# FFN schedule: one plain pair per layer instead of two, new part boundaries, and new pacing of the background right-factor generator

A Trainium2 kernel in Tile, reviewed for correctness before it was run.

## The reference

~~~python
import math
import jax, jax.numpy as jnp
from jax import lax
import numpy as np
D_MODEL = 1024
BATCH = 1
SEQ = 512
DEPTH = 2
N_A_LAYERS = DEPTH // 2
N_B_LAYERS = DEPTH - N_A_LAYERS
CONV_WIDTH = 31
HEAD_DIM = 64
N_HEADS = D_MODEL // HEAD_DIM
N_KV_HEADS = N_HEADS // 4
GROUP = N_HEADS // N_KV_HEADS
WINDOW = 128
BLOCK = 128
N_BUCKETS = 32
MAX_DISTANCE = 128
D_FF = -(-8 * D_MODEL // (3 * 256)) * 256
EPS = 1e-6
NEG_INF = -1e30
kernel_name = "yoco_conformer_swa_sink_hybrid"
def rmsnorm(x, g):
    xf = x.astype(jnp.float32)
    xf = xf * lax.rsqrt(jnp.mean(xf * xf, axis=-1, keepdims=True) + EPS)
    return (xf * g.astype(jnp.float32)).astype(x.dtype)
def layernorm(x, g, b):
    xf = x.astype(jnp.float32)
    mu = jnp.mean(xf, axis=-1, keepdims=True)
    var = jnp.mean(jnp.square(xf - mu), axis=-1, keepdims=True)
    y = (xf - mu) * lax.rsqrt(var + EPS) * g.astype(jnp.float32) + b.astype(jnp.float32)
    return y.astype(x.dtype)
def swiglu_ffn(x, w_up, w_down):
    gate, up = jnp.split(x @ w_up, 2, axis=-1)
    return (jax.nn.silu(gate) * up) @ w_down
def conformer_conv(x, w_pw1, b_pw1, w_dw, b_dw, ln_g, ln_b, w_pw2, b_pw2):
    a = jax.nn.glu(x @ w_pw1 + b_pw1, axis=-1)
    y = lax.conv_general_dilated(
        a, w_dw[:, None, :].astype(a.dtype), window_strides=(1,),
        padding=((CONV_WIDTH - 1, 0),),
        dimension_numbers=('NWC', 'WIO', 'NWC'),
        feature_group_count=D_MODEL) + b_dw
    y = jax.nn.silu(layernorm(y, ln_g, ln_b))
    return y @ w_pw2 + b_pw2
def t5_causal_bucket(dist):
    max_exact = N_BUCKETS // 2
    d = jnp.maximum(dist, 0)
    log_ratio = jnp.log(jnp.maximum(d, 1).astype(jnp.float32) / max_exact) / math.log(MAX_DISTANCE / max_exact)
    large = max_exact + (log_ratio * (N_BUCKETS - max_exact)).astype(jnp.int32)
    large = jnp.minimum(large, N_BUCKETS - 1)
    return jnp.where(d < max_exact, d, large)
def banded_sink_attention(q, k, v, sinks, rel_bias):
    B, S = q.shape[0], q.shape[1]
    nb = S // BLOCK
    qb = q.reshape(B, nb, BLOCK, N_KV_HEADS, GROUP, HEAD_DIM)
    kb = k.reshape(B, nb, BLOCK, N_KV_HEADS, HEAD_DIM)
    vb = v.reshape(B, nb, BLOCK, N_KV_HEADS, HEAD_DIM)
    pad = ((0, 0), (1, 0), (0, 0), (0, 0), (0, 0))
    k_band = jnp.concatenate([jnp.pad(kb, pad)[:, :-1], kb], axis=2)
    v_band = jnp.concatenate([jnp.pad(vb, pad)[:, :-1], vb], axis=2)
    s = jnp.einsum('bnqhgd,bnkhd->bnhgqk', qb, k_band,
                   preferred_element_type=jnp.float32) * (HEAD_DIM ** -0.5)
    qi = jnp.arange(BLOCK, dtype=jnp.int32)
    kj = jnp.arange(2 * BLOCK, dtype=jnp.int32)
    dist = qi[:, None] + BLOCK - kj[None, :]
    in_window = (dist >= 0) & (dist < WINDOW)
    bias = rel_bias.astype(jnp.float32)[t5_causal_bucket(dist)]
    bias = jnp.transpose(bias, (2, 0, 1)).reshape(N_KV_HEADS, GROUP, BLOCK, 2 * BLOCK)
    key_pos = (jnp.arange(nb, dtype=jnp.int32)[:, None] - 1) * BLOCK + kj[None, :]
    mask = in_window[None, :, :] & (key_pos >= 0)[:, None, :]
    s = jnp.where(mask[None, :, None, None], s + bias, NEG_INF)
    sink = sinks.astype(jnp.float32).reshape(N_KV_HEADS, GROUP, 1, 1)
    m = jnp.maximum(jnp.max(s, axis=-1, keepdims=True), sink)
    p = jnp.exp(s - m)
    probs = p / (jnp.sum(p, axis=-1, keepdims=True) + jnp.exp(sink - m))
    o = jnp.einsum('bnhgqk,bnkhd->bnqhgd', probs.astype(v.dtype), v_band)
    return o.reshape(B, S, N_HEADS * HEAD_DIM)
def setup_inputs(seed: int = 0) -> dict:
    key = jax.random.key(seed)
    ks = jax.random.split(key, 24)
    f32 = jnp.float32
    D, HD, KVD = D_MODEL, N_HEADS * HEAD_DIM, N_KV_HEADS * HEAD_DIM
    nrm = lambda k, shape, scale: jax.random.normal(k, shape, f32) * scale
    gain = lambda k, shape: 1.0 + 0.05 * jax.random.normal(k, shape, f32)
    return {
        "x": jax.random.normal(ks[0], (BATCH, SEQ, D), f32),
        "norm_mix": gain(ks[1], (DEPTH, D)),
        "norm_ffn": gain(ks[2], (DEPTH, D)),
        "conv_w_pw1": nrm(ks[3], (N_A_LAYERS, D, 2 * D), D ** -0.5),
        "conv_b_pw1": nrm(ks[4], (N_A_LAYERS, 2 * D), 0.02),
        "conv_w_dw": nrm(ks[5], (N_A_LAYERS, CONV_WIDTH, D), CONV_WIDTH ** -0.5),
        "conv_b_dw": nrm(ks[6], (N_A_LAYERS, D), 0.02),
        "conv_ln_g": gain(ks[7], (N_A_LAYERS, D)),
        "conv_ln_b": nrm(ks[8], (N_A_LAYERS, D), 0.02),
        "conv_w_pw2": nrm(ks[9], (N_A_LAYERS, D, D), D ** -0.5),
        "conv_b_pw2": nrm(ks[10], (N_A_LAYERS, D), 0.02),
        "norm_kv": gain(ks[11], (D,)),
        "w_kv": nrm(ks[12], (D, 2 * KVD), D ** -0.5),
        "w_q": nrm(ks[13], (N_B_LAYERS, D, HD), D ** -0.5),
        "w_o": nrm(ks[14], (N_B_LAYERS, HD, D), HD ** -0.5),
        "sinks": nrm(ks[15], (N_B_LAYERS, N_HEADS), 0.5),
        "rel_bias": nrm(ks[16], (N_BUCKETS, N_HEADS), 0.5),
        "ffn_w_up": nrm(ks[17], (DEPTH, D, 2 * D_FF), D ** -0.5),
        "ffn_w_down": nrm(ks[18], (DEPTH, D_FF, D), D_FF ** -0.5),
        "norm_final": gain(ks[19], (D,)),
    }
def reference(x, norm_mix, norm_ffn, conv_w_pw1, conv_b_pw1, conv_w_dw, conv_b_dw,
              conv_ln_g, conv_ln_b, conv_w_pw2, conv_b_pw2, norm_kv, w_kv, w_q, w_o,
              sinks, rel_bias, ffn_w_up, ffn_w_down, norm_final):
    B, S = x.shape[0], x.shape[1]
    h = x
    k_shared = v_shared = None
    for l in range(DEPTH):
        if l < N_A_LAYERS:
            i = l
            h = h + conformer_conv(rmsnorm(h, norm_mix[l]), conv_w_pw1[i], conv_b_pw1[i],
                                   conv_w_dw[i], conv_b_dw[i], conv_ln_g[i], conv_ln_b[i],
                                   conv_w_pw2[i], conv_b_pw2[i])
        else:
            if l == N_A_LAYERS:
                kv = rmsnorm(h, norm_kv) @ w_kv
                k_flat, v_flat = jnp.split(kv, 2, axis=-1)
                k_shared = k_flat.reshape(B, S, N_KV_HEADS, HEAD_DIM)
                v_shared = v_flat.reshape(B, S, N_KV_HEADS, HEAD_DIM)
            j = l - N_A_LAYERS
            q = (rmsnorm(h, norm_mix[l]) @ w_q[j]).reshape(B, S, N_HEADS, HEAD_DIM)
            attn = banded_sink_attention(q, k_shared, v_shared, sinks[j], rel_bias)
            h = h + attn @ w_o[j]
        h = h + swiglu_ffn(rmsnorm(h, norm_ffn[l]), ffn_w_up[l], ffn_w_down[l])
    return rmsnorm(h, norm_final)
_drawn_inputs = setup_inputs
def setup_inputs(seed=0):
    import zlib
    import numpy as np
    out = dict(_drawn_inputs(seed))
    spreads = {}
    factors = {'conv_b_pw1': 3.659, 'conv_ln_b': 4.162, 'norm_kv': 4.739, 'sinks': 8.0}
    for name, (base, spread) in spreads.items():
        noise = np.random.default_rng([zlib.crc32(name.encode()), seed]).standard_normal(out[name].shape)
        drawn = base * np.exp(spread * noise) if base else spread * noise
        out[name] = __import__('jax').numpy.asarray(drawn.astype(out[name].dtype))
    for name, factor in factors.items():
        out[name] = (out[name] * factor).astype(out[name].dtype)
    return out
~~~

## The kernel before

This version passed the check below.

Parts that the change does not touch are left out, as marked.

~~~python
from contextlib import ExitStack, nullcontext
import numpy as np
import concourse.bass as bass
import concourse.tile as tile
from concourse import mybir
from concourse.masks import make_identity
from concourse._compat import with_exitstack
F32 = mybir.dt.float32
F32R = mybir.dt.float32r
AF = mybir.ActivationFunctionType
ALU = mybir.AluOpType
PSUM = bass.MemoryType.PSUM
DRAM = bass.MemoryType.DRAM
P = 128
D = 1024
S = 512
FF = 2816
KT = D // P
FT = FF // P
TAPS = 31
PAD = TAPS - 1
NH = 16
HD = 64
NBLK = S // P
BAND = 2 * P
NBUCKET = 32
EPS = 1e-6
NEG = -1e30
N_WARM = 9
HALVES0 = ((0, 2), (2, 5), (5, 8), (8, 11))
HALVES1 = ((0, 2), (2, 6), (6, 9))
PLAIN = (2, 2)
LAST = (9, 11)
ROUNDS = (3, 4, 3, 4, 3, 4, 4, 5)
N_DIAG = (0, 0, 0, 0, 0, 0, 0, 4)
N_DVE = (9, 8, 9, 8, 9, 8, 8, 4)
ROUND_COLS = [4 * sum(ROUNDS[:ct]) for ct in range(KT + 1)]
Q_HEADS = [g * 8 + s * 4 + j for g in range(2) for j in range(4) for s in range(2)]
HEAD_COLS = np.concatenate([np.arange(h * HD, (h + 1) * HD) for h in Q_HEADS])
PARAM_COLS = {}
_c = 0
for _n, _k in (("mix0", 8), ("mix1", 8), ("ffn0", 8), ("ffn1", 8), ("b1", 16), ("bdw", 8),
               ("lng", 8), ("lnb", 8), ("b2", 8), ("kv", 8), ("fin", 8)):
    PARAM_COLS[_n] = _c
    _c += _k
NPARAM = _c
def chunk_plan():
    plan = []
    def pw1():
        plan.extend(("pw1", ct, half) for ct in range(KT) for half in range(2))
    def pw2():
        for g in range(2):
            for kp in range(KT // 2):
                plan.append(("pw2", kp, g))
    def ups(layer, lo, hi):
        for pair in range(lo, hi):
            if pair >= PLAIN[layer]:
                plan.extend(("prod", layer, pair, j) for j in range(7))
                continue
            for half in range(2):
                for which in range(2):
                    plan.append(("up", layer, pair, half, which))
    def ffn(layer, lo, hi):
        ups(layer, lo, hi)
        for g in range(2):
            for kp in range(lo, hi):
                plan.append(("down", layer, kp, g))
    pw1()
    pw2()
    for part in HALVES0:
        ffn(0, *part)
    for part in range(2):
        for half in range(2):
            plan.append(("kv", part, half))
    for quarter in range(4):
        for half in range(2):
            plan.append(("q", half, quarter))
    for part in range(2):
        for g in range(2):
            for kp in range(2):
                plan.append(("o", part * 2 + kp, g))
    for part in HALVES1:
        ffn(1, *part)
    ups(1, *LAST)
    for kp in range(*LAST):
        for g in range(2):
            plan.append(("down", 1, kp, g))
    return plan
PLAN = chunk_plan()
CHUNKS = [c for c in dict.fromkeys(PLAN) if c[0] != "prod"]
CHUNKS += [("up", layer, pair, half, which) for layer in range(2) for pair in range(PLAIN[layer], FT // 2)
           for which in range(2) for half in range(2)]
CHUNK_AT = {c: i for i, c in enumerate(CHUNKS)}
def lay_weights(w):
    out = np.empty((len(CHUNKS), P, 1024), np.float32)
    q = w["w_q"][0][:, HEAD_COLS]
    o = w["w_o"][0][HEAD_COLS, :]
    for i, c in enumerate(CHUNKS):
        if c[0] == "pw1":
            t = w["conv_w_pw1"][0].reshape(2, 4, P, 2, KT, P)[c[2], :, :, :, c[1]].reshape(4, P, 2 * P)
        elif c[0] in ("kv", "up", "q"):
            if c[0] == "q":
                src, half, col = q, c[1], c[2] * 256
            elif c[0] == "kv":
                src, half, col = w["w_kv"], c[2], c[1] * 256
            else:
                src, half, col = w["ffn_w_up"][c[1]], c[3], c[4] * FF + c[2] * 256
            t = src[half * 512:(half + 1) * 512, col:col + 256].reshape(4, P, 256)
        else:
            src = {"pw2": w["conv_w_pw2"][0], "o": o}.get(c[0])
            if src is None:
                src = w["ffn_w_down"][c[1]]
            kp, g = c[-2], c[-1]
            t = src[kp * 256:(kp + 1) * 256, g * 512:(g + 1) * 512].reshape(2, P, 512)
        out[i].reshape(P, t.shape[0], t.shape[2])[...] = t.transpose(1, 0, 2)
    return out
def lay_rounds(w):
    taps = w["conv_w_dw"][0].reshape(TAPS, KT, 4, 32)
    t = np.empty((4, 32, ROUND_COLS[-1]), np.float32)
    for ct, r in enumerate(ROUNDS):
        j = TAPS - N_DIAG[ct] - 4 * r
        part = taps[j:j + 4 * r, ct].reshape(r, 4, 4, 32)
        t[:, :, ROUND_COLS[ct]:ROUND_COLS[ct + 1]] = part.transpose(1, 3, 2, 0).reshape(4, 32, 4 * r)
    return t.reshape(P, -1)
def lay_params(w):
    vecs = {
        "mix0": w["norm_mix"][0], "mix1": w["norm_mix"][1],
        "ffn0": w["norm_ffn"][0], "ffn1": w["norm_ffn"][1],
        "b1": w["conv_b_pw1"][0], "bdw": w["conv_b_dw"][0],
        "lng": w["conv_ln_g"][0], "lnb": w["conv_ln_b"][0],
        "b2": w["conv_b_pw2"][0], "kv": w["norm_kv"], "fin": w["norm_final"],
    }
    return np.concatenate([vecs[n].reshape(-1, P) for n in PARAM_COLS]).T.copy()
def band_onehot():
    dist = np.arange(128)
    half = NBUCKET // 2
    ratio = np.log(np.maximum(dist, 1).astype(np.float32) / half) / np.float32(np.log(128 / half))
    large = np.minimum(half + (ratio * (NBUCKET - half)).astype(np.int32), NBUCKET - 1)
    bucket = np.where(dist < half, dist, large)
    t = np.zeros((NBUCKET + 1, 3 * P), np.float32)
    t[NBUCKET, :] = 1.0
    for j in range(128, 256):
        t[NBUCKET, j] = 0.0
        t[bucket[255 - j], j] = 1.0
    return t
@with_exitstack
def hybrid_trunk(ctx: ExitStack, tc: tile.TileContext, xT, W, prm_in, wdw_in, rnd_in, sinks, relb, onehot, fin, out):
    nc = tc.nc
    cpool = ctx.enter_context(tc.tile_pool(name="const", bufs=1))
    quads = ctx.enter_context(tc.tile_pool(name="quads", bufs=11))
    wpool = ctx.enter_context(tc.tile_pool(name="wts", bufs=4))
    tmp = ctx.enter_context(tc.tile_pool(name="tmp", bufs=5))
    small = ctx.enter_context(tc.tile_pool(name="small", bufs=4))
    ps = ctx.enter_context(tc.tile_pool(name="ps", bufs=8, space=PSUM))
    dpool = ctx.enter_context(tc.tile_pool(name="dram", bufs=1, space=DRAM))
    ctr = [0]
    def uid(s):
        ctr[0] += 1
        return f"{s}{ctr[0]}"
    def bank():
        return ps.tile([P, 512], F32, tag="bank", name=uid("bank"))
    def quad(dt=F32R):
        return quads.tile([P, 4, 512], dt, tag="quad", name=uid("quad"))
    def temp():
        return tmp.tile([P, 512], F32, tag="tmp", name=uid("tmp"))
    def f32(ap):
        return ap.bitcast(F32)
    stream = {"dma": 0, "split": 0, "use": 0}
    raws, splits = {}, {}
    str_pool = [None]
    DMA_AHEAD, SPLIT_AHEAD = 6, 3
    lo_engine = [nc.vector]
    split_limit, held = [2 * KT], [()]
    four = {}
    def load_block(i):
        _, layer, pair, j = PLAN[i]
        if j == 0:
            four[layer, pair] = str_pool[0].tile([P, 3, 1024], F32, tag="blocks", name=uid("blocks"))
        if j < 2:
            r = raws[i] = wpool.tile([P, 1024], F32, tag="raw", name=uid("raw"), bufs=4)
            nc.sync.dma_start(r, W[CHUNK_AT["up", layer, pair, j, 0]])
            nc.sync.dma_start(four[layer, pair][:, j], W[CHUNK_AT["up", layer, pair, j, 1]])
    def block(i):
        _, layer, pair, j = PLAN[i]
        b21, b22, s1 = (four[layer, pair][:, n] for n in range(3))
        a11, a12 = raws[i - j], raws.get(i - j + 1)
        if j == 0:
            return a11
        if j == 1:
            nc.vector.tensor_add(s1, b21, b22)
            nc.vector.tensor_add(b21, a11, b21)
            return a12
        if j == 2:
            nc.vector.tensor_add(a11, s1, a11)
            nc.vector.tensor_add(a12, a12, a11)
            return a11
        if j == 6:
            raws.pop(i - 6), raws.pop(i - 5)
        return (s1, b21, a12, b22)[j - 3]
    def load(upto):
        while stream["dma"] < min(len(PLAN), upto):
            i = stream["dma"]
            if PLAN[i][0] == "prod":
                if str_pool[0] is None:
                    return
                load_block(i)
                stream["dma"] += 1
                continue
            r = wpool.tile([P, 1024], F32, tag="raw", name=uid("raw"), bufs=4)
            nc.sync.dma_start(r, W[CHUNK_AT[PLAN[i]]])
            raws[i] = r
            stream["dma"] += 1
# ... lines 213 to 220 left out
    def split_chunk(i):
        r = block(i) if PLAN[i][0] == "prod" else raws.pop(i)
        stream["split"] = i + 1
        hi = wpool.tile([P, 1024], F32R, tag="whi", name=uid("whi"))
        lo = wpool.tile([P, 1024], F32R, tag="wlo", name=uid("wlo"))
# ... lines 226 to 231 left out
    class Turn:
        last = None
        def __call__(self, op, *args, **kw):
            with tc.issue_after(self.last) if self.last is not None else nullcontext():
                self.last = op(*args, **kw).ins
    jobs, background, rate, seen = [], [], [0], [0]
    def job(gen, *points):
        jobs.append([gen, points, 0])
# ... lines 240 to 265 left out
    def get(*key):
        advance()
        pace()
        due[0] += rate[0]
        tick(int(due[0]))
        due[0] -= int(due[0])
# ... lines 272 to 296 left out
    HALF = (slice(0, 256), slice(256, 512))
    hT = cpool.tile([P, KT, S], F32, tag="h", name="h")
    h = [hT[:, i, :] for i in range(KT)]
    prm = cpool.tile([P, NPARAM], F32, tag="prm", name="prm")
    conv_stage = ExitStack()
    cv = conv_stage.enter_context(tc.tile_pool(name="conv", bufs=2))
    wdw = cv.tile([P, KT, TAPS], F32, tag="wdw", name="wdw", bufs=1)
    nc.scalar.dma_start(prm, prm_in)
    warm = small.tile([P, 4], F32, tag="warm", name="warm")
# ... lines 306 to 308 left out
    for i in range(2):
        early.append(tuple(wpool.tile([P, 1024], dt, tag=tag, name=uid(tag), **kw) for dt, tag, kw in
                           ((F32, "raw", dict(bufs=4)), (F32R, "whi", {}), (F32R, "wlo", {}))))
    rnd = cv.tile([P, ROUND_COLS[-1]], F32, tag="rnd", name="rnd", bufs=1)
# ... lines 313 to 326 left out
    ones_c = cpool.tile([P, 1], F32, tag="ones_c", name="ones_c")
    nc.gpsimd.memset(ones_c, 1.0)
    ones_m = cpool.tile([P, P], F32, tag="ones_m", name="ones_m")
# ... lines 330 to 333 left out
    ident = cpool.tile([P, P], F32, tag="ident", name="ident")
    make_identity(nc, ident)
    eye = cpool.tile([P, 32], F32, tag="eye", name="eye")
# ... lines 337 to 339 left out
    mhalf = cpool.tile([P, 4], F32, tag="mhalf", name="mhalf")
# ... lines 341 to 344 left out
    class Rms:
# ... lines 346 to 359 left out
        def step1(self):
# ... lines 361 to 367 left out
            ms = small.tile([P, 4], F32, tag="ms", name=uid("ms"))
            self.had = nc.vector.tensor_scalar(ms, st[:, 0:4], 1.0 / D, EPS, op0=ALU.mult, op1=ALU.add).ins
            self.rs = small.tile([P, 4], F32, tag="rs", name=uid("rs"))
# ... lines 371 to 383 left out
    def new_bc():
        return tmp.tile([P, 512], F32, tag="rsbc", name=uid("rsbc"), bufs=1)
# ... lines 386 to 405 left out
    def ffn_part(layer, part, xg, rms=None, on_h=None):
        lo, hi = (HALVES0, HALVES1)[layer][part]
        hid = ffn_prod(layer, lo, hi, xg) if rms is None else ffn_up(layer, lo, hi, xg, rms)
        for g in range(2):
# ... lines 410 to 442 left out
    def right_factors(row, x):
        tiles = [str_pool[0].tile([P, 3, 1024], F32, tag="blocks", name=uid("blocks")) for _ in range(2)]
# ... lines 445 to 454 left out
        def quad_of(j):
            q = quads.tile([P, 2, 4, 256], F32R, tag="quad", name=uid("quad"))
# ... lines 457 to 546 left out
    with conv_stage:
        sk = cpool.tile([P, NH], F32, tag="sk", name="sk")
        fd = dpool.tile([16, NH, 3 * P], F32, tag="fd", name="fd")
        f1 = dpool.tile([1, NH * 3 * P], F32, tag="f1", name="f1")
# ... lines 551 to 578 left out
        tables = [quads.tile([P, 64, 32], F32, tag="quad", name=uid("tables")) for _ in range(2)]
        sel3 = cv.tile([P, 3], F32, tag="sel", name="sel", bufs=1)
# ... lines 581 to 628 left out
        class Conv:
# ... lines 630 to 648 left out
            def gate(self):
                ct = self.ct
                rs_bc = rms0.step2()
                a = self.a = cv.tile([P, PAD + S], F32, tag="apad", name=uid("apad"), bufs=3)
# ... lines 653 to 660 left out
                q = self.q = cv.tile([P, 4, S + 4 * (max(ROUNDS) - 1)], F32, tag="shifted", name=uid("shifted"), bufs=4)
                row = PAD + S
                ad = dpool.tile([P, row], F32, tag=uid("rows"), name=uid("rowsd"))
# ... lines 664 to 685 left out
                tok, c = (slice(0, S), self.c) if half is None else (HALF[half], self.c[half])
                w = weights_of[self.ct]
                for n in range(self.r):
                    for g in range(4):
                        in_turn(c[g * 32:(g + 1) * 32, :], w[:, g * self.r + n, :],
                                self.q[:, g, 4 * n + tok.start:4 * n + tok.stop], start=n == 0 and not self.n_diag,
                                stop=n == self.r - 1 and not self.n_diag, skip_group_check=True)
            def join(self, half):
                in_turn(self.c[half], ident, y[self.ct][:, HALF[half]], start=False, stop=True, skip_group_check=True)
            def products(self):
                ct, acc = self.ct, None
                for j in range(self.nd, self.j0):
                    pr = next_of(0, slots)
                    src = self.a[:, j:j + S]
                    if acc is None:
                        nc.scalar.activation(pr, src, AF.Identity, scale=self.tap(j), bias=col("bdw", ct))
                        acc = pr
                        continue
                    nc.scalar.mul(pr, src, self.tap(j))
                    to = accs[ct % 4] if j == self.j0 - 1 else pr
                    nc.gpsimd.tensor_add(to, acc, pr)
                    acc = to
                self.acc = acc
            def taps(self):
                ct, nd, c = self.ct, self.nd, bank()
                for i in range(nd):
                    src, to = self.a[:, i:i + S], y[ct] if i == nd - 1 else c
                    if i == 0 and ct < 4:
                        tapped(nc.vector.tensor_scalar, to, src, self.tap(i), None, op0=ALU.mult)
                    else:
                        tapped(nc.vector.scalar_tensor_tensor, to, src, self.tap(i), c if i else shift,
                               op0=ALU.mult, op1=ALU.add)
                nc.gpsimd.tensor_add(y[ct], y[ct], self.acc)
            def last(self):
                ct = self.ct
                self.joined = nc.vector.tensor_add(y[ct], self.c, y[ct]).ins
                if ct == 3:
                    nc.gpsimd.tensor_add(y[ct], y[ct], shift)
        tapped = Turn()
        convs = [Conv(ct) for ct in range(KT)]
        st = [None]
        def shift_rows():
            b = bank()
            for e in range(2):
                in_turn(b, ones_m, y[e], start=e == 0, stop=e == 1)
            nc.scalar.mul(shift, b, -1.0 / 256)
            for t in y[0:2]:
                nc.vector.tensor_add(t, t, shift)
            nc.gpsimd.tensor_add(y[2], y[2], shift)
        def sums(*cts):
            if st[0] is None:
                st[0] = bank()
            src = []
            for i in cts:
                sq = next_of(1, sqs)
                nc.scalar.square(sq, y[i])
                src += [y[i], sq]
            for n, t in enumerate(src):
                in_turn(st[0][n * 32:(n + 1) * 32, :], ones32, t, start=cts[0] == 0, stop=cts[0] == KT - 2 - n // 2 * 2)
        def idle(n):
            t = bank()
            for _ in range(n):
                in_turn(t, ones_m, y[0], start=True, stop=True)
        def means():
            sc = temp()
            nc.scalar.copy(sc, st[0])
            b = bank()
            for n in range(NBLK):
                in_turn(b[:, 2 * n:2 * n + 2], sc[:, n * P:(n + 1) * P], sel, start=n == 0, stop=False)
            return b
        def last_sums(b, c, half):
            tok = HALF[half]
            halves_turn(nc.vector.tensor_copy, y[KT - 1][:, tok], c[half])
            sq = next_of(1, sqs)
            silu_after.append(nc.scalar.square(sq[:, tok], c[half]).ins)
            for i, t in enumerate((y[KT - 1], sq)):
                for n in range(2 * half, 2 * half + 2):
                    in_turn(b[:, 2 * n + i:2 * n + i + 1], t[:, n * P:(n + 1) * P], inv_d, start=False,
                            stop=i == 1 and n == NBLK - 1)
        halves_turn, silu_after = Turn(), []
        def scales(b):
            with tc.issue_after(silu_after[-1]):
                nc.scalar.activation(warm, warm, AF.Silu)
            dve = Turn()
            mv, m2, var, rr = (small.tile([P, 4], F32, tag=n, name=uid(n)) for n in ("mv", "m2", "var", "rr"))
            dve(nc.vector.tensor_copy, mv, b[:, 0:8:2])
            dve(nc.vector.tensor_mul, m2, mv, mv)
            dve(nc.vector.scalar_tensor_tensor, var, b[:, 1:8:2], EPS, m2, op0=ALU.add, op1=ALU.subtract)
            nc.gpsimd.tensor_tensor(rr, var, mhalf, op=ALU.pow)
            pm = spread(mv, in_turn)
            prs = spread(rr, in_turn)
            idle(2)
            return pm, prs
        def inside(ct):
            def at(half, n):
                if ct == 1 and (half, n) == (0, 5):
                    rms0.step1()
                    round_weights((0, 1, 2, 3), rms0.had)
                if ct == 1 and (half, n) == (1, 1):
                    rms0.step2()
                    convs[0].gate()
                    split_limit[0] = 2 * KT
                    held[0] = (convs[0].gated,)
                    held[0] = (split_chunk(5)[1],)
                    convs[0].products()
                    convs[0].taps()
                if half == 1 and n == 7 and ct == 2:
                    convs[0].rounds()
                    convs[0].last()
                if (half, n) == (1, 3) and 3 <= ct < KT - 2:
                    convs[ct - 2].rounds()
                    convs[ct - 2].last()
                if half == 1 and n == 7:
                    if ct == 3:
                        table()
                    if ct == 4:
                        table_rows()
                    if ct == 4:
                        shift_rows()
                    if ct in (5, 6):
                        sums(2 * ct - 10, 2 * ct - 9)
            return at
        table_in()
        for ct, c in enumerate(convs):
            c.project(inside(ct))
            if ct:
                c.begin()
        for c in convs[KT - 4:KT - 1]:
            c.rounds()
            c.last()
        split_limit[0] = 1 << 30
        held[0] = (tapped.last, convs[KT - 2].joined)
        advance()
        end = convs[KT - 1]
        end.diagonals()
        sums(KT - 4, KT - 3)
        sums(KT - 2)
        b = None
        for half in range(2):
            end.rounds(half)
            end.join(half)
            b = means() if b is None else b
            last_sums(b, end.c, half)
        pm, prs = scales(b)
        z = Act(KT)
        dve, act, ts = Turn(), Turn(), [temp() for _ in range(KT)]
        for i in range(KT):
            t, ln = ts[i], dict(scale=col("lng", i), bias=col("lnb", i))
            dve(nc.vector.tensor_sub, t, y[i], pm)
            dve(nc.vector.tensor_mul, t, t, prs)
            if i == 0:
                act(nc.scalar.activation, z[i][0], t, AF.Silu, **ln)
                act(nc.scalar.activation, t, t, AF.Silu, **ln)
            else:
                act(nc.scalar.activation, t, t, AF.Silu, **ln)
                act(nc.scalar.copy, z[i][0], t)
            if i:
                dve(nc.vector.tensor_sub, z[i - 1][1], ts[i - 1], f32(z[i - 1][0]))
        dve(nc.vector.tensor_sub, z[KT - 1][1], ts[KT - 1], f32(z[KT - 1][0]))
    def pw2(z, nxt):
        for g in range(2):
            banks = down_group([(("pw2", kp, g), 2 * kp) for kp in range(KT // 2)], lambda kt: z[kt])
            for m in range(4):
                i = g * 4 + m
                nc.vector.scalar_tensor_tensor(h[i], banks[m], col("b2", i), h[i], op0=ALU.add, op1=ALU.add)
                nxt.on_h(i)
    attn = ExitStack()
    table_pool = attn.enter_context(tc.tile_pool(name="table", bufs=1))
    bias = table_pool.tile([P, NH, BAND], F32, tag="bias", name="bias", bufs=1)
    blocks = ExitStack()
    str_pool[0] = blocks.enter_context(tc.tile_pool(name="blocks", bufs=2))
    def read_bias():
        for p in range(0, P, 16):
            yield
            nc.sync.dma_start(bias[p:p + 16, :, :],
                              bass.AP(tensor=fd.tensor, offset=fd.offset + 127 - p,
                                      ap=[[NH * 3 * P - 1, 16], [3 * P, NH], [1, BAND]]))
    base = seen[0]
    job(read_bias(), (base + 6, 0), (base + 36, 9))
    def factors(gain, n, x):
        for _ in range(4):
            yield
        rs2 = n.rms.step2().rearrange("p (j s) -> p j s", j=2)
        def row(i, dst):
            nc.vector.scalar_tensor_tensor(dst, h[i].rearrange("p (j s) -> p j s", j=2), col(gain, i), rs2,
                                           op0=ALU.mult, op1=ALU.mult)
        yield from right_factors(row, x)
    def ffn_parts(layer, parts, n, on_h=None):
        gain = n.gains[0]
        right = {}
        background.append(factors(gain, n, right))
        rate[0] = 1.5
        ffn_part(layer, 0, n.x[gain], n.rms)
        flush()
        rate[0] = 0
        for part in range(1, parts):
            ffn_part(layer, part, right, None, on_h if part == parts - 1 else None)
        return right
    n0 = Next(("ffn0",))
    pw2(z, n0)
    nxt = Next(("kv", "mix1"))
    if True:
        ffn_parts(0, 4, n0, nxt.on_h)
        blocks.close()
        str_pool[0] = None
        at = attn.enter_context(tc.tile_pool(name="attn", bufs=2))
        x, rms = nxt.x, nxt.rms
        background.append(nxt.later())
        rate[0] = 2
        xkv = x["kv"]
        kq = quads.tile([P, 2, 2, 512], F32R, tag="quad", name="kq")
        vq = quads.tile([P, 4, 2, 2, HD], F32, tag="quad", name=uid("vq"))
        kb = [bank() for _ in range(2)]
        for half in range(2):
            whi, wlo = get("kv", 0, half)
            for k in range(4):
                for m in range(2):
                    sl = slice(m * P, (m + 1) * P)
                    mm3(kb[m], (whi[:, k, sl], wlo[:, k, sl]), xkv[half * 4 + k],
                        half == 0 and k == 0, half == 1 and k == 3)
        rms.step1()
        vb = [bank() for _ in range(4)]
        for half in range(2):
            whi, wlo = get("kv", 1, half)
            for k in range(4):
                xh, xl = xkv[half * 4 + k]
                for n in range(4):
                    ts = slice(n * P, (n + 1) * P)
                    mm3(vb[n][:, 0:256], (xh[:, ts], xl[:, ts]), (whi[:, k, :], wlo[:, k, :]),
                        half == 0 and k == 0, half == 1 and k == 3)
            if half == 0:
                rs_bc = rms.step2()
                rs = rms.rs
                for m in range(2):
                    t = temp()
                    nc.vector.tensor_mul(t, kb[m], rs_bc)
                    split((kq[:, 0, m, :], kq[:, 1, m, :]), t)
        flush()
        rate[0] = 0
        for n in range(4):
            nc.vector.tensor_scalar(vq[:, n].rearrange("p a g c -> p (a g c)"), vb[n][:, 0:256], rs[:, n:n + 1], None,
                                    op0=ALU.mult)
        qs, os_ = {}, {}
        turn[0] = None
        def query(gp, jp, on_step=None):
            qs[gp, jp] = None
            banks = [bank() for _ in range(2)]
            for half in range(2):
                whi, wlo = get("q", half, 2 * gp + jp)
                order = [(k, m) for k in range(4) for m in range(2)]
                if half == 1:
                    order = [(k, m) for m in range(2) for k in range(4)]
                for n, (k, m) in enumerate(order):
                    sl = slice(m * P, (m + 1) * P)
                    mm3_in_turn(banks[m], (whi[:, k, sl], wlo[:, k, sl]), xq[half * 4 + k], half == 0 and k == 0, half == 1 and k == 3)
                    if half == 1 and k == 3:
                        if m == 0:
                            qs[gp, jp] = quad()
                        t = temp()
                        nc.vector.scalar_tensor_tensor(t, banks[m], -HD ** -0.5, rs_bc, op0=ALU.mult, op1=ALU.mult)
                        split((qs[gp, jp][:, m, :], qs[gp, jp][:, 2 + m, :]), t)
                    if n == 2 and on_step is not None:
                        on_step()
        class Unit:
            def __init__(self, gp, jp, n):
                self.gp, self.jp, self.n = gp, jp, n
                self.qt = slice(n * P, (n + 1) * P)
                self.k0 = max(n - 1, 0) * P
                self.nk = 1 if n == 0 else 2
                self.w = self.nk * P
            def scores(self, first):
                gp, jp, w = self.gp, self.jp, self.w
                rows = [slice(HD * g, HD * (g + 1)) for g in range(2)]
                heads = [gp * 8 + g * 4 + 2 * jp + e for g in range(2) for e in range(2)]
                sc = self.sc = at.tile([P, 4, 1 + BAND], F32, tag="sc", name=uid("sc"), bufs=4)
                sinks4 = sk.rearrange("p (a g j e) -> p a g j e", a=2, g=2, j=2)[:, gp, :, jp, :]
                nc.gpsimd.tensor_copy(sc[:, :, 0].rearrange("p (g e) -> p g e", g=2), sinks4)
                self.m4 = small.tile([P, 4], F32, tag="m4", name=uid("m4"))
                pbs = [bank().rearrange("p (a b) -> p a b", a=2) for _ in range(2)]
                if first:
                    in_turn(pbs[1][0:1, 0, 0:1], ones_c, ones_c, start=True, stop=True)
                for e in range(2):
                    for a, b in ((0, 0), (0, 1), (1, 0)):
                        for g in range(2):
                            in_turn(pbs[g][:, e, :], qs[gp, jp][rows[g], 2 * a + e, self.qt],
                                    kq[rows[g], b, gp, self.k0:self.k0 + BAND], start=a + b == 0, stop=a == 1)
                for u, hd in enumerate(heads):
                    nc.vector.tensor_tensor_reduce(
                        sc[:, u, 1:1 + w], pbs[u // 2][:, u % 2, 0:w], bias[:, hd, BAND - w:BAND],
                        op0=ALU.add, op1=ALU.min, scale=1.0, scalar=sk[:, hd:hd + 1],
                        accum_out=self.m4[:, u:u + 1])
            def softmax(self):
                sc, w = self.sc, self.w
                sm = small.tile([P, 4], F32, tag="sm", name=uid("sm"))
                for j in range(4):
                    nc.scalar.activation(sc[:, j, 0:1 + w], sc[:, j, 0:1 + w], AF.Exp, bias=self.m4[:, j:j + 1],
                                         scale=-1.0, accum_out=sm[:, j:j + 1])
                nc.vector.reciprocal(sm, sm)
                for j in range(4):
                    nc.gpsimd.tensor_scalar(sc[:, j, 1:1 + w], sc[:, j, 1:1 + w], sm[:, j:j + 1], 0.0,
                                            op0=ALU.mult, op1=ALU.add)
            def transposes(self):
                self.pts = []
                for kb_ in range(self.nk):
                    pt = bank()
                    for j in range(4):
                        in_turn(pt[:, j * P:(j + 1) * P], self.sc[:, j, 1 + kb_ * P:1 + (kb_ + 1) * P], ident,
                                is_transpose=True, start=True, stop=True)
                    pr = at.tile([P, 512], F32, tag="prt", name=uid("prt"), bufs=4)
                    (nc.vector.tensor_copy if kb_ else nc.scalar.copy)(pr, pt)
                    self.pts.append(pr)
            def values(self):
                gp, jp = self.gp, self.jp
                po = bank()[:, 0:BAND]
                for kb_ in range(self.nk):
                    blk = self.k0 // P + kb_
                    for g in range(2):
                        in_turn(po[g * HD:(g + 1) * HD, :], vq[:, blk, gp, g, :], self.pts[kb_][:, g * BAND:(g + 1) * BAND],
                                start=kb_ == 0, stop=kb_ == self.nk - 1)
                if self.n == 0:
                    os_[gp, jp] = quad()
                hi, lo = (os_[gp, jp][:, 2 * a:2 * a + 2, self.qt] for a in range(2))
                src = po.rearrange("p (j q) -> p j q", j=2)
                nc.scalar.copy(hi, src)
                nc.vector.tensor_sub(lo, src, f32(hi))
        def pipeline():
            two = [[Unit(gp, jp, n) for n in (b, b + 1)] for gp in range(2) for jp in range(2) for b in range(0, NBLK, 2)]
            for t in range(len(two) + 2):
                now = two[t] if t < len(two) else ()
                for u in now:
                    u.scores(u is now[0])
                for u in two[t - 2] if t >= 2 else ():
                    u.values()
                for u in two[t - 1] if 1 <= t <= len(two) else ():
                    u.transposes()
                for u in now:
                    u.softmax()
                yield
        xq = x["mix1"]
        query(0, 0)
        pipe = pipeline()
        def step():
            next(pipe, None)
        for gp, jp in ((0, 1), (1, 0), (1, 1)):
            query(gp, jp, step)
        nxt = Next(("ffn1",))
        for part in range(2):
            for g in range(2):
                chunks = [get("o", part * 2 + kp, g) for kp in range(2)]
                for ms in ((0, 1), (2, 3)):
                    banks = {m: bank() for m in ms}
                    order = [(kt, m) for kt in range(4) for m in ms]
                    for n, (kt, m) in enumerate(order):
                        sl = slice(m * P, (m + 1) * P)
                        o, k = os_[part, kt // 2], kt % 2
                        mm3_in_turn(banks[m], tuple(w[:, k, sl] for w in chunks[kt // 2]), (o[:, k, :], o[:, 2 + k, :]),
                                    kt == 0, kt == 3)
                        if part == 0 and n == 2:
                            step()
                    for m in ms:
                        i = g * 4 + m
                        nc.vector.tensor_add(h[i], banks[m], h[i])
                        if part == 1:
                            nxt.on_h(i)
    attn.close()
    blocks = ExitStack()
    str_pool[0] = blocks.enter_context(tc.tile_pool(name="blocks", bufs=2))
    right = ffn_parts(1, 3, nxt)
    hid = ffn_prod(1, *LAST, right)
    blocks.close()
    res = ctx.enter_context(tc.tile_pool(name="res", bufs=2))
    gain = res.tile([P, D], F32, tag="gain", name="gain", bufs=1)
    nc.sync.dma_start(gain, fin.to_broadcast([P, D]))
    chunks = {}
    class Block:
        def __init__(self, b):
            self.b, self.tok = b, slice(b * P, (b + 1) * P)
            self.banks = [bank(), bank()]
            self.ss = small.tile([P, 4], F32, tag="ss", name=uid("ss"))
# ... lines 1065 to 1077 left out
        def half(self, g):
            ss, b = self.ss, self.banks[g]
            sq = res.tile([P, 512], F32, tag="sq", name=uid("sq"))
# ... lines 1081 to 1083 left out
            else:
                nc.vector.scalar_tensor_tensor(ss[:, 3:4], ss[:, 1:2], 1.0 / D, ss[:, 2:3], op0=ALU.mult, op1=ALU.add)
                rs = small.tile([P, 1], F32, tag="rs1", name=uid("rs1"))
                nc.gpsimd.tensor_tensor(rs, ss[:, 3:4], mhalf[:, 0:1], op=ALU.pow)
                self.rs = rs
            t = res.tile([P, 512], F32, tag="hg", name=uid("hg"), bufs=5)
# ... lines 1090 to 1117 left out
def kernel(**inputs):
# ... lines 1119 to 1134 left out
    args = [nc.dram_tensor(n, a.shape, mybir.dt.from_np(a.dtype), kind="ExternalInput").ap()
            for n, a in arrays.items()]
    args.append(nc.dram_tensor("out_0_dram", (S, D), F32, kind="ExternalOutput").ap())
# ... lines 1138 to 1142 left out
~~~

## The change

The first pair(s) of each FFN layer run as plain split matmuls while the right-hand factors of the seven-product scheme are built in the background. The change cuts this plain lead-in from two pairs to one, so that one more pair per layer takes seven block products instead of eight. The part boundaries move to keep at most four pairs of hidden tiles alive. The background rate doubles to 3 steps per chunk, and the generator waits 7 steps before asking for the RMS scale, so the factors still get 18 steps within the shorter lead-in.

~~~diff
--- before.py
+++ after.py
@@ -26,11 +26,11 @@
 NBUCKET = 32
 EPS = 1e-6
 NEG = -1e30
 N_WARM = 9
-HALVES0 = ((0, 2), (2, 5), (5, 8), (8, 11))
-HALVES1 = ((0, 2), (2, 6), (6, 9))
-PLAIN = (2, 2)
+HALVES0 = ((0, 1), (1, 4), (4, 7), (7, 11))
+HALVES1 = ((0, 1), (1, 5), (5, 9))
+PLAIN = (1, 1)
 LAST = (9, 11)
 ROUNDS = (3, 4, 3, 4, 3, 4, 4, 5)
 N_DIAG = (0, 0, 0, 0, 0, 0, 0, 4)
 N_DVE = (9, 8, 9, 8, 9, 8, 8, 4)
@@ -862,9 +862,9 @@
                                       ap=[[NH * 3 * P - 1, 16], [3 * P, NH], [1, BAND]]))
     base = seen[0]
     job(read_bias(), (base + 6, 0), (base + 36, 9))
     def factors(gain, n, x):
-        for _ in range(4):
+        for _ in range(7):
             yield
         rs2 = n.rms.step2().rearrange("p (j s) -> p j s", j=2)
         def row(i, dst):
             nc.vector.scalar_tensor_tensor(dst, h[i].rearrange("p (j s) -> p j s", j=2), col(gain, i), rs2,
@@ -873,9 +873,9 @@
     def ffn_parts(layer, parts, n, on_h=None):
         gain = n.gains[0]
         right = {}
         background.append(factors(gain, n, right))
-        rate[0] = 1.5
+        rate[0] = 3
         ffn_part(layer, 0, n.x[gain], n.rms)
         flush()
         rate[0] = 0
         for part in range(1, parts):
~~~

## The check

The check is the build for the chip, then a run in the instruction-level simulator with its race detector on. The run must end, and the outputs must be finite and agree with the reference within bounds. The ways it can end:

A. it passes
B. a data race: two accesses to the same memory (SBUF, PSUM or DRAM) that nothing orders, a PSUM bank conflict among them
C. a semaphore race: a wait that different increments can meet, or an increment or clear that is not ordered with a wait and can change what the wait sees
D. deadlock or hang: instructions wait on each other for ever, whether the build finds the cycle, the simulator stops, or the run times out
E. NaN or inf turns up in an output or on the way
F. wrong values: finite, but they differ from the reference by more than the check allows
G. a read of memory that was never written or still holds another tile's data, or an access out of bounds
H. the build refuses the kernel: no space, an operand or instruction that the hardware rules do not allow, or a check of the builder such as low-precision accumulation
I. the chip stops the program with an error

## The review, before the run

**Coverage and layout.** `HALVES0` still covers pairs 0 to 10. `HALVES1` plus `LAST` does too. `PLAN`, `CHUNKS` and `lay_weights` derive from the same constants, and the trailing `CHUNKS` loop supplies the four "up" blocks for every pair from `PLAIN[layer]` on. Indices agree.

**Quad slots (11).** The right factors take seven quads (`[P, 2, 4, 256]` each) and a part of four pairs takes four hidden quads. That makes 11, as the old (2, 6) part already needed. In the lead-in, x holds 4, hid 2 and the factors 7, which is 13. The last two factors can wait for x, which is free after the plain ups. Safe.

**Step count.** The old lead-in had 8 up and 4 down gets at 1.5, giving 18 ticks. The new one has 4 and 2 gets at 3, also 18. `n.rms.step2()` runs on the 8th tick, inside the third get. This may need `rms.step1()` before then. The body of `ffn_up` is not shown, but the kv code calls step1 after two gets, so the choice of 7 looks matched to it. A small risk of a trace-time error remains.

**Slots of tag "blocks" (`bufs=2`).** This is the place that deserves the least trust. Two users share the tag:
- `right_factors` takes two tiles: `tiles = [str_pool[0].tile([P, 3, 1024], F32, tag="blocks", ...) for _ in range(2)]`.
- `load_block` takes one per product pair and writes it at once by DMA, `nc.sync.dma_start(four[layer, pair][:, j], ...)`.

The only gate in `load` is `if str_pool[0] is None: return`, and the pool is opened before `pw2`. Nothing makes a product load wait for the factors' tiles.

Number the gets of the lead-in from 1, with base the plan index of the first up. `advance()` runs before the ticks and loads about `DMA_AHEAD = 6` entries ahead.

Before the change, the first "prod" entry was base+12, so its load came at about get 8. The generator passed its 4 yields, then step2, and entered `right_factors` on tick 5, in get 4. By the end of get 7 ten ticks had run. At two rows per tick that is rows 0 to 7, enough to have written both factor tiles first. Pair 2's block tile came third and waited for them harmlessly.

After the change, the first "prod" entry is base+6, so its load is issued at get 2 at the latest. The generator uses ticks 1 to 7 for the yields and tick 8 for step2. It enters `right_factors` on tick 8 as well, in get 3. The order of first writes is now: pair 1's block tile, factor tile 0, factor tile 1. The first two take both slots, and factor tile 1 must wait for pair 1's block tile.

That tile is released only after its products are split, the last being j=6, which reads `b22`. The splits go into `whi`/`wlo`, with 4 slots each. Product 6 therefore needs three of products 0 to 5 to have been consumed by matmuls.

The rows are written as `[P, 2, 256]`, so the natural layout puts K half 0 in tile 0 and K half 1 in tile 1. Only products whose right factor uses K half 0 alone can then run: the plain first block and the one sum of its two blocks, two at most. All others need tile 1. So the block tile waits for matmuls, the matmuls wait for factor tile 1, and factor tile 1 waits for the block tile. Reordering other ready work does not break this cycle. Layer 1 has the same arithmetic.

**Races, PSUM, numerics.** Tile places the waits, and the per-pair use of banks is unchanged. One more pair per layer through the seven-product form adds little rounding error. No new uninitialised read is visible.

The doubt left is in the hidden bodies of `advance`, `ffn_up` and `right_factors`. A gate there could save the order, and a late step1 could fail the trace.

A 13%, B 1%, C 1%, D 76%, E 1%, F 2%, G 1%, H 5%, I 0%

Forecast: D

## The result

The version deadlocked.

~~~text
DeadlockException: Deadlock detected!
Tile blocks248_1733 (needed by I-1769, InstTensorScalarPtr from kernel.py::870) is waiting for a slot of tag 'blocks' of pool 'blocks' (bufs=2); all of that tag's slots are held by blocks236_1677, blocks247_1732.
Tile raw314_2246 (needed by I-2247, InstDMACopy from kernel.py::181) is waiting for a slot of tag 'raw' of pool 'wts' (bufs=4); all of that tag's slots are held by raw243_1719, raw288_1987, raw291_2019, raw311_2214.
Tile whi292_2022 (needed by I-2024, InstTensorCopy from kernel.py::229) is waiting for a slot of tag 'whi' of pool 'wts' (bufs=4); all of that tag's slots are held by whi268_1865, whi283_1927, whi285_1956, whi289_1990.
If the tiles on a line above must be live at the same time, raise bufs= for their tag or give some of them another tag.
  line 1138, in kernel: with tile.TileContext(nc, schedule_with_timeline_sim=True) as tc:
~~~

## The repair

A later version passed the same check. Against the failing version:

~~~diff
--- before.py
+++ after.py
@@ -434,20 +434,19 @@
                         order = [(k, m) for m in range(2) for k in range(4)]
                     for k, m in order:
                         sl = slice(m * P, (m + 1) * P)
                         mm3(banks[which * 2 + m], (whi[:, k, sl], wlo[:, k, sl]), xg[half * 4 + k],
                             half == 0 and k == 0, half == 1 and k == 3)
                     if half == 0 and which == 1:
                         rms.step1()
             evac(pair, banks)
         return hid
-    def right_factors(row, x):
-        tiles = [str_pool[0].tile([P, 3, 1024], F32, tag="blocks", name=uid("blocks")) for _ in range(2)]
+    def right_factors(row, x, tiles):
         b = [[t[:, n] for n in range(2)] for t in tiles]
         t3 = tiles[0][:, 2]
         def parts(j, src, sign=1):
             hi, lo = quad_of(j)
             if sign > 0:
                 nc.scalar.copy(hi, src)
                 nc.vector.tensor_sub(lo, src, f32(hi))
             else:
                 nc.scalar.mul(hi, src, -1.0)
@@ -844,56 +843,55 @@
         dve(nc.vector.tensor_sub, z[KT - 1][1], ts[KT - 1], f32(z[KT - 1][0]))
     def pw2(z, nxt):
         for g in range(2):
             banks = down_group([(("pw2", kp, g), 2 * kp) for kp in range(KT // 2)], lambda kt: z[kt])
             for m in range(4):
                 i = g * 4 + m
                 nc.vector.scalar_tensor_tensor(h[i], banks[m], col("b2", i), h[i], op0=ALU.add, op1=ALU.add)
                 nxt.on_h(i)
     attn = ExitStack()
-    table_pool = attn.enter_context(tc.tile_pool(name="table", bufs=1))
-    bias = table_pool.tile([P, NH, BAND], F32, tag="bias", name="bias", bufs=1)
     blocks = ExitStack()
-    str_pool[0] = blocks.enter_context(tc.tile_pool(name="blocks", bufs=2))
+    str_pool[0] = blocks.enter_context(tc.tile_pool(name="blocks", bufs=3))
     def read_bias():
         for p in range(0, P, 16):
             yield
             nc.sync.dma_start(bias[p:p + 16, :, :],
                               bass.AP(tensor=fd.tensor, offset=fd.offset + 127 - p,
                                       ap=[[NH * 3 * P - 1, 16], [3 * P, NH], [1, BAND]]))
-    base = seen[0]
-    job(read_bias(), (base + 6, 0), (base + 36, 9))
-    def factors(gain, n, x):
-        for _ in range(7):
+    def factors(gain, n, x, tiles):
+        for _ in range(6):
             yield
         rs2 = n.rms.step2().rearrange("p (j s) -> p j s", j=2)
         def row(i, dst):
             nc.vector.scalar_tensor_tensor(dst, h[i].rearrange("p (j s) -> p j s", j=2), col(gain, i), rs2,
                                            op0=ALU.mult, op1=ALU.mult)
-        yield from right_factors(row, x)
+        yield from right_factors(row, x, tiles)
     def ffn_parts(layer, parts, n, on_h=None):
         gain = n.gains[0]
         right = {}
-        background.append(factors(gain, n, right))
-        rate[0] = 3
+        tiles = [str_pool[0].tile([P, 3, 1024], F32, tag="blocks", name=uid("blocks")) for _ in range(2)]
+        background.append(factors(gain, n, right, tiles))
+        rate[0] = 4
         ffn_part(layer, 0, n.x[gain], n.rms)
         flush()
         rate[0] = 0
         for part in range(1, parts):
             ffn_part(layer, part, right, None, on_h if part == parts - 1 else None)
         return right
     n0 = Next(("ffn0",))
     pw2(z, n0)
     nxt = Next(("kv", "mix1"))
     if True:
         ffn_parts(0, 4, n0, nxt.on_h)
         blocks.close()
         str_pool[0] = None
+        bias = attn.enter_context(tc.tile_pool(name="table", bufs=1)).tile([P, NH, BAND], F32, tag="bias", name="bias")
+        job(read_bias(), (seen[0] + 1, 0), (seen[0] + 5, 9))
         at = attn.enter_context(tc.tile_pool(name="attn", bufs=2))
         x, rms = nxt.x, nxt.rms
         background.append(nxt.later())
         rate[0] = 2
         xkv = x["kv"]
         kq = quads.tile([P, 2, 2, 512], F32R, tag="quad", name="kq")
         vq = quads.tile([P, 4, 2, 2, HD], F32, tag="quad", name=uid("vq"))
         kb = [bank() for _ in range(2)]
         for half in range(2):
@@ -1043,19 +1041,19 @@
                         if part == 0 and n == 2:
                             step()
                     for m in ms:
                         i = g * 4 + m
                         nc.vector.tensor_add(h[i], banks[m], h[i])
                         if part == 1:
                             nxt.on_h(i)
     attn.close()
     blocks = ExitStack()
-    str_pool[0] = blocks.enter_context(tc.tile_pool(name="blocks", bufs=2))
+    str_pool[0] = blocks.enter_context(tc.tile_pool(name="blocks", bufs=3))
     right = ffn_parts(1, 3, nxt)
     hid = ffn_prod(1, *LAST, right)
     blocks.close()
     res = ctx.enter_context(tc.tile_pool(name="res", bufs=2))
     gain = res.tile([P, D], F32, tag="gain", name="gain", bufs=1)
     nc.sync.dma_start(gain, fin.to_broadcast([P, D]))
     chunks = {}
     class Block:
         def __init__(self, b):
~~~

## Which parts matter

Each of these was run through the same check:

- only the part of the repair at lines 891 to 1052 (from `at = attn.enter_context(tc.tile_pool(name="attn", bufs=2))`) of the failing version: was refused by the build ("ValueError: Not enough space for pool "attn" with 24.125 kb per partition, max_allocated=0 in MemoryType.SB. There was 8.84375 kb per partition left /   Pool allocated at kernel.py:893 /   line 1141, in kernel: hybrid_trunk(tc, *args)")
- the repair without its part at lines 853 to 856 (from `table_pool = attn.enter_context(tc.tile_pool(name="table", bufs=1))`) of the failing version: was refused by the build ("ValueError: Not enough space for pool "attn" with 24.125 kb per partition, max_allocated=0 in MemoryType.SB. There was 8.84375 kb per partition left /   Pool allocated at kernel.py:891 /   line 1139, in kernel: hybrid_trunk(tc, *args)")

## Why

**The fault.** Two kinds of tile share the tag "blocks", which has two slots. `right_factors` names two with `[str_pool[0].tile([P, 3, 1024], F32, tag="blocks", name=uid("blocks")) for _ in range(2)]`. `load_block` names one per product pair and writes it at once by DMA. Besides its bound `upto`, the only gate in `load` is `if str_pool[0] is None: return`, and the pool is already open.

With `PLAIN = (1, 1)` the lead-in of a layer is four ups and two downs. The first "prod" entry is therefore the seventh entry of the layer's FFN; before, it was the thirteenth. Loads run about `DMA_AHEAD` = 6 entries ahead, so the pair's tile is written in the first gets. The factor generator, now behind seven yields, reaches its rows only later.

**Order in the message.** The comprehension takes two consecutive uids, so blocks247 and blocks248 are factor tiles 0 and 1. I-1769 at line 870 is the `row` write. blocks236 has an earlier uid and, of the two users shown, can only come from `load_block`. In code order:
- the product pair's tile blocks236 is written first and takes a slot;
- blocks247 takes the other slot;
- blocks248 is written next and finds none, so the later writer waits for the earlier holders.

blocks236 is free only after product j=6 is split, because `block` returns `b22` there. A split needs a "whi" slot. All four are held and whi292 waits (line 229, inside `split_chunk`). Those slots are freed by matmuls. All product matmuls but product 0's need right factors that need blocks248. blocks247 is held until the same factors are built. The raw line follows from this: line 181 is `load_block`'s own DMA, with four raws not yet released.

The message does not print the matmul edges; they follow from the code's structure. Which products hold the four whi slots is not settled, because the body of `advance` is left out.

**The repair.** By the code's structure, `bufs=3` on both blocks pools removes the cycle that the message prints (not run on its own). One pair tile and both factor tiles can then be live together, and the next pair's tile waits for a release that can come. This is a cure by capacity.

The move of `bias` pays for the third slot. A blocks slot is 3 × 1024 × 4 bytes = 12 KiB and `bias` is 16 × 256 × 4 = 16 KiB. Both part runs allocate `bias` twice and are refused with 8.84375 kb left. With one `bias` that is about 24.84 KiB, enough for "attn" (24.125) or for two blocks slots (24), but not for three (36). With `bias` out of the first FFN about 40.84 KiB is free and 36 fits. This is arithmetic. The new points of the `read_bias` job follow the move.

Calling `tile()` earlier, in `ffn_parts`, should change nothing by itself, since a slot is given at the first write. The six yields and `rate[0] = 4` change when the rows are written. Whether the repair needs them is not settled. `HALVES0`, `HALVES1` and `PLAIN` stay as in the failing version and pass.

**What the runs decide.** Both part runs stop on space before any slot cycle could be found. They show that `bias` cannot be allocated in both places. They do not show which line removes the deadlock. The smallest repair the evidence supports is `bufs=3` in both places with `bias` and its job moved (not run on its own).

## On a chip

The build stops with the cycle, so there is no program for a chip to run. Had the same cyclic waits been emitted, they could never be met, and the Trainium skill's page "Debugging Trainium Hangs" lists an unsatisfiable set of dependencies as a cause of kernel hangs. The cycle comes from the two slots and the code's write order, not from a quirk of the checker.

## The review in hindsight

The review was right, and the message bears out its order of first writes: product pair's tile, factor tile 0, factor tile 1, with the last one waiting. The deciding step was to count where the first "prod" entry falls (base+6 instead of base+12) against the six-entry load-ahead. It then asked who writes a "blocks" tile first, instead of stopping at the 18 ticks that match before and after.

Two supporting claims went further than the code shown. "Only products whose right factor uses K half 0 alone can then run", two at most, assumes how the rows fill the two tiles and which factor each product takes. The message confirms only that four whi slots were held and a fifth split waited.

The ticks-per-get count rests on the left-out body of `tick`. By that count the repair's six yields at rate 4 would run `step2` in the second get, before the `rms.step1()` that follows that chunk's matmuls, yet the repair passes. Either the exact get numbers are off or `step2`, whose body is left out, can be called before `step1`; the message bears out the order of first writes either way.

## What to carry to other kernels

When a change moves a stage boundary, list every user of each tile tag and write out the new order of first writes against `bufs`; a prefetch that runs ahead may now take a slot that an earlier producer still needs. If the tile that waits feeds the work that would free every one of the holders, that is a deadlock, even when total step counts are unchanged. Before adding a slot, add up the bytes per partition of all pools open at that time, because by the arithmetic above a third slot here does not fit beside `bias`.
